# A change to a kernel

A Trainium2 kernel in raw Bass. Each change is traced through the code before it is run; then its result is given, and at the end why.

## The inputs

From the reference program:

~~~python
D_MODEL = 1024
BATCH = 1
SEQ = 512
DEPTH = 1
N_META = 16
BLOCK = 128
MLA_HEADS = 8
QK_NOPE = 64
QK_ROPE = 32
V_HEAD = 64
Q_LORA = 256
KV_LORA = 128
ROPE_THETA = 10000.0
MLA_WIDTH = MLA_HEADS * V_HEAD
CONV_CH = 512
CONV_K = 31
CONV_WIDTH = CONV_CH
MIX_WIDTH = MLA_WIDTH + CONV_WIDTH
IN_COLS = 2 * CONV_CH + Q_LORA + KV_LORA + QK_ROPE
N_KEYS = 128
N_EXPERTS = N_KEYS * N_KEYS
PEER_HEADS = 8
PEER_DK = 128
PEER_DK_HALF = PEER_DK // 2
PEER_TOPK = 16
PEER_CHUNK = 128
NORM_EPS = 1e-6
DEPTH_2 = 2
N_A_LAYERS = DEPTH_2 // 2
N_B_LAYERS = DEPTH_2 - N_A_LAYERS
CONV_WIDTH_2 = 3
FFN_HIDDEN = -(-8 * D_MODEL // (3 * 256)) * 256
N_HEADS = 16
N_KV_GROUPS = 4
HEADS_PER_GROUP = N_HEADS // N_KV_GROUPS
HEAD_DIM = 64
L_CMP = 32
D_CMP = 16
L_SLC = 64
N_SEL = 16
WINDOW = 512
CMP_HIDDEN = 256
Q_BLOCK = 64
N_KV_SETS = 6
RMS_EPS = 1e-5
NEG_INF = -1e30
FORCE_BONUS = 1e4
_drawn_inputs = setup_inputs
def setup_inputs(seed=0):
    out = dict(first_inputs(seed))
    for name, value in second_inputs(seed + 1).items():
        if name != "x":
            out[name + "_2"] = value
    return out
def setup_inputs(seed=0):
    import zlib
    import numpy as np
    out = dict(_drawn_inputs(seed))
    spreads = {}
    factors = {'g_q': 3.397,
     'b_conv_ln': 3.054,
     'g_out_attn': 3.25,
     'g_out_conv': 3.24,
     'g_ffn_norm': 7.147,
     'kv_norm_2': 8.0,
     'cmp_pe_k_2': 22.827,
     'cmp_pe_v_2': 60.604,
     'b_norm_2': 8.0,
     'f_norm_2': 3.506}
    for name, (base, spread) in spreads.items():
        noise = np.random.default_rng([zlib.crc32(name.encode()), seed]).standard_normal(out[name].shape)
        drawn = base * np.exp(spread * noise) if base else spread * noise
        out[name] = __import__('jax').numpy.asarray(drawn.astype(out[name].dtype))
    for name, factor in factors.items():
        out[name] = (out[name] * factor).astype(out[name].dtype)
    return out
~~~

## The kernel

This version passes the check below. Parts that the changes do not touch are left out, as marked.

~~~python
from contextlib import ExitStack
import numpy as np
import concourse.bass as bass
from concourse import mybir
F32 = mybir.dt.float32
F32R = mybir.dt.float32r
F16 = mybir.dt.float16
U32 = mybir.dt.uint32
ALU = mybir.AluOpType
ACT = mybir.ActivationFunctionType
AX = mybir.AxisListType.X
P = 128
D = 1024
DT = D // P
SEQ = 512
# ... lines 16 to 41 left out
HD = 64
# ... lines 43 to 71 left out
class Count:
# ... lines 73 to 77 left out
    def wait(self):
        self.eng.wait_ge(self.sem, self.n)
    def link(self, ins):
        self.step(ins)
        self.wait()
# ... lines 83 to 147 left out
class Feed:
    SLOTS = 3
    def __init__(self, nc, ctx, sb, parts):
        self.at = nc.sbuf_base
        self.buf = sb("w", [P, self.SLOTS, D])
        self.hi = sb("w_hi", [P, self.SLOTS, D], F32R)
        self.lo = sb("w_lo", [P, self.SLOTS, D], F32R)
# ... lines 155 to 212 left out
class SplitLinear:
    def __init__(self, st, slots, tiles, part, name="lin"):
        self.slots, self.tiles, self.ring = slots, tiles, part
        assert part.count >= len(tiles)
# ... lines 217 to 226 left out
    def run(self, pe, only=None):
        for n, x in enumerate(self.tiles):
# ... lines 229 to 249 left out
            for i, k in enumerate(x["ks"]):
# ... lines 251 to 253 left out
                for half, pair in enumerate(x["rhs"](k)):
                    mm = product(pe, self.slots[s][:, half, 0:pair[0].shape[-1]], (whi[:, c], wlo[:, c]), pair,
# ... lines 256 to 271 left out
class Split:
    def __init__(self, hi, lo):
        self.hi, self.lo = hi, lo
    def pair(self, *at):
        return self.hi[at], self.lo[at]
    def write_hi(self, dve, at, src):
        return dve.tensor_copy(self.hi[at], src)
    def write_lo(self, dve, at, src):
        return dve.tensor_tensor(self.lo[at], src, self.hi[at].bitcast(F32), ALU.subtract)
    def write_all(self, dve, own, src, n, there):
        for k in range(n + 1):
            if k:
                own.wait()
            if k < n:
                own.step(self.write_hi(dve, (slice(None), k), src[:, k, :]))
            if k:
                self.write_lo(dve, (slice(None), k - 1), src[:, k - 1, :]).then_inc(there, 1)
# ... lines 289 to 293 left out
class Norm:
# ... lines 295 to 350 left out
    def scale(self, dve, own, src, gain, split, out):
# ... lines 352 to 357 left out
        to, at = split
        for j in range(self.n + 2):
# ... lines 360 to 366 left out
            own.wait()
            if j >= 2:
                dve.nop().then_inc(out, 1)
# ... lines 370 to 407 left out
        self.after = like
# ... lines 409 to 457 left out
class Conv:
# ... lines 459 to 464 left out
    def run(self, dve, own, m, there=CT):
        for _ in range(m):
# ... lines 467 to 469 left out
            c = left[sum(self.taps) % len(left)]
# ... lines 471 to 488 left out
def front(kit, out):
    nc, t = kit.nc, kit.t
    with Stage(kit, "front") as st:
# ... lines 492 to 499 left out
        cqn = Split(st.sb("cq_hi", [P, 2, SEQ], F32R), st.sb("cq_lo", [P, 2, SEQ], F32R))
# ... lines 501 to 538 left out
        with nc.Block() as block:
# ... lines 540 to 555 left out
            def _(pe):
                def keys(c):
# ... lines 558 to 563 left out
                    for half in range(2):
                        mm = pe.matmul(ps[:, 6 + half, 0:HT], wkv[:, c * P:(c + 1) * P],
                                       ckv[:, half * HT:(half + 1) * HT], start=True, stop=True)
# ... lines 567 to 588 left out
            def _(act):
# ... lines 590 to 593 left out
                for key in order:
# ... lines 595 to 609 left out
                    elif kind == "q" and c < 2:
# ... lines 611 to 616 left out
                        act.nop().then_inc(free, 1)
# ... lines 618 to 622 left out
                    for what, c in beside.get(key, ()):
                        if what == "kv":
# ... lines 625 to 630 left out
                            act.nop().then_inc(kv_free, 1)
# ... lines 632 to 643 left out
            def _(dve):
                own = Count(dve, own_sem)
                dve.wait_ge(gains_in, 16)
                for j in range(DT + 1):
                    if j:
                        own.wait()
# ... lines 650 to 661 left out
                for key in order:
                    kind, c = key
                    if kind == "ckv":
# ... lines 665 to 667 left out
                        dve.nop().then_inc(free, 1)
                    elif kind == "cq":
# ... lines 670 to 672 left out
                        dve.nop().then_inc(free, 1)
# ... lines 674 to 677 left out
                    elif kind == "b":
# ... lines 679 to 685 left out
                        dve.nop().then_inc(free, 1)
                        if c == 0:
                            qn.variance(dve)
                    elif kind == "a":
# ... lines 690 to 693 left out
                        dve.nop().then_inc(free, 1)
# ... lines 695 to 701 left out
                    elif kind == "krope":
# ... lines 703 to 707 left out
                        own.wait()
                        dve.nop().then_inc(free, 1)
                        own.link(dve.tensor_tensor(rot[0:ROPE, 0, :], rot[0:ROPE, 0, :], rot[0:ROPE, 1, :], ALU.add))
                        dve.tensor_tensor(kr[:, :], rot[0:ROPE, 0, :], mix.rs[0:ROPE, :], ALU.mult).then_inc(kr_done, 1)
                    elif kind == "q" and c >= 2:
# ... lines 713 to 718 left out
                        own.wait()
                        dve.nop().then_inc(free, 1)
# ... lines 721 to 724 left out
                        own.wait()
                    if key in TAPS:
                        conv.run(dve, own, TAPS[key], there)
                own.wait()
class Attention:
    def __init__(self, st, items, s_slots, pt_slots, o_slots, pcols, flush, lag=2):
        self.items, self.st = items, st
# ... lines 732 to 737 left out
        n = len(items)
# ... lines 739 to 744 left out
        for i, it in enumerate(items):
            self.last[it["bank"]] = i
    def on_pe(self, pe, between=None):
        it, s, n_items = self.items, self.s, len(self.items)
# ... lines 749 to 782 left out
    def on_act(self, act, between=None):
        it, s, n_items = self.items, self.s, len(self.items)
        for n in range(n_items + self.lag + 1):
# ... lines 786 to 818 left out
            for b, i in self.last.items():
# ... lines 820 to 825 left out
    def on_dve(self, dve, between=None):
        it, s, n_items = self.items, self.s, len(self.items)
        own = Count(dve, s["steps"])
# ... lines 829 to 851 left out
def mla(kit, io):
    nc = kit.nc
    with Stage(kit, "mla") as st:
# ... lines 855 to 857 left out
        items = []
        off = 512 - NMETA
        for hp in range(HEADS // 2):
            for j in range(ST):
                for h in (2 * hp, 2 * hp + 1):
                    keys = (j + 1) * P
                    items.append(dict(
# ... lines 865 to 871 left out
        at = Attention(st, items, [flat[:, 0:1024], flat[:, 1024:2048]], [flat[:, 2048:2048 + 640]],
# ... lines 873 to 888 left out
        per_step = -(-(CK * CT - sum(conv.taps)) // conv_steps)
        first = conv_steps + 1
        with nc.Block() as block:
# ... lines 892 to 913 left out
            def _(act):
                def square(row):
                    act.wait_ge(at.s["flushed"], row + 1)
                    act.activation(squares[:, row, :], attn[:, row, :], ACT.Square).then_inc(rows_squared, 1)
                def silu():
                    for c in range(CT):
                        act.wait_ge(ln.out, c + 1)
                        act.activation(acc[:, c, :], acc[:, c, :], ACT.Silu, bias=kit.gain("b_conv_ln", c),
                                       scale=kit.gain("g_conv_ln", c)).then_inc(silu_done, 1)
                    cn.squares(act)
                steps = {first + 2: lambda: ln.squares(act), first + 6: lambda: ln.take_root(act), first + 8: silu,
                         first + 12: lambda: cn.take_root(act)}
                for row in range(CT - 1):
                    steps[8 * row + 7 + at.lag + 3] = lambda row=row: square(row)
                at.on_act(act, lambda n: steps[n]() if n in steps else None)
            @block.vector
            def _(dve):
                own, taps = Count(dve, own_sem), Count(dve, conv_sem)
                conv.new_stage()
                def centre():
                    dve.wait_ge(ln_sum, 1)
                    own.link(dve.tensor_scalar(mu[:, :], ps[:, 6, :], 1.0 / CC, None, ALU.mult))
                    for c in range(CT):
                        dve.tensor_tensor(acc[:, c, :], acc[:, c, :], mu[:, :], ALU.subtract).then_inc(centred, 1)
                    dve.wait_ge(centred, CT)
                def factor():
                    dve.wait_ge(cn.root, 1)
                    own.link(dve.reciprocal(cn.rs, cn.rs))
                steps = {first + 1: centre, first + 3: lambda: ln.sum_on_dve(dve), first + 5: lambda: ln.variance(dve),
                         first + 7: lambda: ln.finish(dve, own), first + 9: lambda: cn.sum_on_dve(dve),
                         first + 11: lambda: cn.variance(dve), first + 13: factor,
                         first + 14: lambda: cn.scale(dve, own, cn.src, cn.gain, None, cn.out)}
                def between(n):
                    if n < conv_steps:
                        conv.run(dve, taps, per_step)
                    if n == conv_steps:
                        taps.wait()
                        for c in range(1, CT):
                            if c > 1:
                                dve.wait_ge(conv_done, c - 1)
                            dve.tensor_tensor(total[:, :], total[:, :] if c > 1 else acc[:, 0, :], acc[:, c, :], ALU.add)\
                               .then_inc(conv_done, 1)
                    if n in steps:
                        steps[n]()
                at.on_dve(dve, between)
HB = 8
# ... lines 960 to 972 stand in the diff
    U0, V0 = 2 * DT, 2 * DT + NK
    with Stage(kit, "peer") as st:
        ps = st.banks()
        xn, idx4, gate4 = io["xn"], io["idx"], io["gate"]
        base = nc.sbuf_base
        slab = st.sb("slab", [P, 54816 // 4])
        def at(name, off, shape, dt=F32):
            return nc.alloc_sbuf_tensor_at(f"peer_{name}", shape, dt, offset=base + off)
        keys = at("keys", 0, [P, PH, NK])
        qT = at("qT", 4096, [P, PH, SEQ])
        sc = at("scores", 20480, [P, NS, NK])
        rest = at("rest", 28672, [P, NS, NK])
        sv = at("sv", 36864, [P, PH, 2, TOPK])
        si = at("si", 37888, [P, NS, TOPK], U32)
        sif = at("sif", 38912, [P, 2, TOPK, PH], F16)
        cand = at("cand", 39424, [P, PH, NCAND])
        tops = at("tops", 43008, [P, PH, TOPK])
        sel = at("sel", 43520, [P, PH, TOPK], U32)
        ab = at("ab", 39424, [P, 4, PH * TOPK], U32)
        abf = at("abf", 46080, [P, 4, PH * TOPK])
        second = at("second", 48128, [P, PH * TOPK])
        ab16 = at("ab16", 48640, [P, 2, TOPK, PH], F16)
        three = at("three", 49152, [P, 3, PH * TOPK])
        tot = at("tot", 50688, [P, PH])
        places = at("places", 50720, [P, TOPK, TOPK * PH], F16)
        left = rest[:, :, :].rearrange("p (h a) n -> p h (a n)", a=2)[:, :, 0:NCAND]
# ... lines 999 to 1010 stand in the diff
                               mine=at(f"chosen_here{g}", small, [P, 2, n], U32),
                               fold=at(f"fold{g}", small + 8 * n, [P, n])))
# ... lines 1013 to 1019 stand in the diff
        mix = Split(nc.alloc_sbuf_tensor_at("peer_mix_hi", [P, 2 * CT, SEQ], F32R, offset=shared),
                    nc.alloc_sbuf_tensor_at("peer_mix_lo", [P, 2 * CT, SEQ], F32R, offset=shared + 2 * CT * SEQ * 4))
        G_at = shared + 2 * NK * QB * 4
        G = nc.alloc_sbuf_tensor_at("peer_gathered", [P, ROWS, D], F32, offset=G_at)
        rows = nc.alloc_sbuf_tensor_at("peer_token_rows", [P, D], F32, offset=G_at)
        chosen = nc.alloc_sbuf_tensor_at("peer_chosen", [P, 2, PH * TOPK], U32, offset=G_at + 4 * D)
        for g, x in enumerate(groups):
            x["acc"] = nc.alloc_sbuf_tensor_at(f"peer_gather_sum{g}", [P, D], F32, offset=shared + g * D * 4)
        an_bufs = (at("an_sq", 4096, [P, 2, SEQ]), at("an_rs", 8192, [P, SEQ]), io["attn_sum"])
        otmp = at("o_tmp", 12288, [P, 2, SEQ])
        Gs = nc.alloc_sbuf_tensor_at("peer_gates_out", [P, 2, NK, QB], F32, offset=shared)
        O2 = nc.alloc_sbuf_tensor_at("peer_second_hot", [P, 2, HB, NK], F16, offset=io["mixT_at"])
        O1 = nc.alloc_sbuf_tensor_at("peer_first_hot", [P, 2, 2, HB, NK], F16, offset=io["mixT_at"] + 2 * HB * NK * 2)
        iota = st.sb("iota", [P, NK], F16)
        Ao = st.sb("act_out", [P, AS, SEQ])
        groups[0]["row"] = nc.alloc_sbuf_tensor_at("peer_row_here0", [P, D], F32, offset=io["mixT_at"] + 12288)
        for g, x in enumerate(groups[1:]):
            x["row"] = st.sb(f"row_here{g + 1}", [P, D])
        total = nc.alloc_sbuf_tensor_at("peer_fn_total", [P, SEQ], F32, offset=io["mixT_at"] + 12288)
        ntmp = nc.alloc_sbuf_tensor_at("peer_fn_tmp", [P, 2, SEQ], F32, offset=io["mixT_at"])
        a_dram = nc.dram_tensor("peer_act", (NK * P, DTOK), F32, kind="Internal").ap()
        g_dram = nc.dram_tensor("peer_gate", (NK // QUAD * P, DTOK * QUAD), F32, kind="Internal").ap()
        mix_high, mix_split, o_free = st.sem("mix_high"), st.sem("mix_split"), st.sem("o_free")
        keys_in, places_in = st.sem("keys_loaded"), st.sem("places_loaded")
        normed = st.sem("rows_normed")
        hsum = st.sem("residual_added")
        q_copied = st.sem("q_copied")
        scored = st.sem("scored")
        s_copied = st.sem("s_copied")
        s_used = st.sem("s_used")
        shifted = st.sem("shifted")
        exped = st.sem("exped")
        ready = st.sem("gates_ready")
        turned = st.sem("turned")
        taken = st.sem("turned_copied")
        hot = st.sem("hot_made")
        gated = st.sem("gates_summed")
        gcopied = st.sem("gates_copied")
        g_stored = [st.sem(f"gates_stored{i}") for i in range(2)]
        g_in = [st.sem(f"gates_in{i}") for i in range(2)]
        gelued = st.sem("gelued")
        a_stored = [st.sem(f"act_stored{i}") for i in range(AS)]
        a_in = [st.sem(f"act_in{i}") for i in range(AS)]
        weighed = st.sem("weighed")
        w_hi, w_lo = st.sem("w_rounded"), st.sem("w_split")
        odone = st.sem("second_done")
        oadded = st.sem("second_added")
        own_sem = st.sem("vector_steps")
        experts_known = st.sem("experts_known")
        rows_turned = st.sem("rows_turned")
        rows_copied = st.sem("rows_copied")
        spread = st.sem("tokens_spread")
        fetched = [st.sem(f"expert_rows_in{i}") for i in range(ROWS)]
        row_used = st.sem("expert_rows_used")
        dotted = st.sem("dots_done")
        dots_gelued = st.sem("dots_gelued")
        summed = st.sem("gathered_sum_done")
        fn = Late(st, "fn", kit.real, DT, EPS1, lambda j: kit.gain("g_ffn_norm", j), ps[:, 4, :],
                  need=(hsum, lambda j: j + 1), bufs=(Ao[:, 0:2, :], Ao[:, 2, :], total))
        an = Late(st, "an", lambda j: io["mixT"][:, j, :], CT, EPS1, lambda j: kit.gain("g_out_attn", j), ps[:, 5, :],
                  bufs=an_bufs)
        ORDER = list(range(CT, 2 * CT)) + list(range(CT))
        PAIRS = (0, 2, 6)
        def output(n):
            def by(pe, whi, wlo):
                at = PAIRS[n % 3]
                if n >= 3:
                    pe.wait_ge(o_free, n - 2)
                for x, k in enumerate(ORDER):
                    pe.wait_ge(mix_split, x + 1)
                    c = slice(k * P, (k + 1) * P)
                    mm = product(pe, ps[:, at + x // CT, :], (whi[:, c], wlo[:, c]), mix.pair(slice(None), k),
                                 x % CT == 0, x % CT == CT - 1)
                return mm
            return by
        tiles = [tile(("o", n), by=output(n)) for n in range(DT)]
        tiles += [tile(("q", n), lambda k: [raw.pair(slice(None), k)], need=(fn.split, lambda k: k + 1))
                  for n in range(DT)]
        lin = SplitLinear(st, one_bank_slots(ps, 6, 2) + one_bank_slots(ps, 0, 2), tiles, kit.part("peer"))
        PER = HB // 4
        TURN = Q_WEIGHTS + 1
        blocks, START, of_route = [], [], []
        for r, j in enumerate(ROUTE):
            START.append(Q_WEIGHTS * r + len(blocks))
            mine = list(range(j * P, min((j + 1) * P, DTOK), HB))
            of_route.append(range(len(blocks), len(blocks) + len(mine)))
            blocks += mine
        n_blocks, per_slice = len(blocks), QB // HB
        n_slices = n_blocks // per_slice
        score_tile, turn_tile, block_tile = {}, {}, {}
        for r in range(ST):
            for half in range(2):
                score_tile[max(START[r] - 4, 0) + half] = (r, half)
# ... lines 1113 to 1118 stand in the diff
        SHARES = STEPS - EARLY + 3
        def second_step(n):
            return n - SHARES - 1 if 0 <= n - SHARES - 1 < STEPS else None
        with nc.Block() as block:
            @block.sync
            def _(sp):
                sp.dma_start(keys[:, :, :], t["peer_keys"].rearrange("p (h n) -> p h n", h=PH)).then_inc(keys_in, 16)
                sp.dma_start(iota[:, :], t["c_iota"]).then_inc(places_in, 16)
                lin.ring.load_to(sp, U0 + 3)
                sp.wait_ge(q_copied, DT)
                sp.dma_start(places[:, :, :], t["c_places"].rearrange("p (a n) -> p a n", a=TOPK)).then_inc(places_in, 16)
                lin.ring.load_to(sp, U0 + 5)
                stored = 0
                def load_gates(q):
                    if q >= 2:
                        sp.wait_ge(weighed, QUAD * (q - 1))
                    sp.dma_start(GQ[:, q % 2, :, :, :].rearrange("p j i t -> p (j i t)"),
                                 g_dram[q * P:(q + 1) * P, :]).then_inc(g_in[q % 2], 16)
                def load_act(n):
                    if n >= AS:
                        sp.wait_ge(weighed, n - AS + 1)
                    sp.dma_start(A[:, n % AS, 0:DTOK], a_dram[n * P:(n + 1) * P, :]).then_inc(a_in[n % AS], 16)
                for c in range(NK + 1):
                    lin.ring.load_to(sp, U0 + c + 6)
                    if c:
                        n = c - 1
                        sp.wait_ge(gelued, n + 1)
                        sp.dma_start(a_dram[n * P:(n + 1) * P, :], Ao[:, n % AS, 0:DTOK]).then_inc(a_stored[n % AS], 16)
                    if c == TURN + 3:
                        sp.wait_ge(experts_known, 2)
                        sp.wait_ge(rows_copied, 1)
                        for x in groups:
                            n, t0 = x["n"], x["first"] - (SEQ - P)
                            for e in range(x["rep"]):
                                sp.dma_start(x["mine"][e * n:(e + 1) * n, :, :],
                                             chosen[t0:t0 + n, :, e * n:(e + 1) * n]).then_inc(spread, 16)
                                sp.dma_start(x["row"][e * n:(e + 1) * n, :], rows[t0:t0 + n, :]).then_inc(spread, 16)
                    b = block_tile.get(c - 1)
                    if b is not None and (b + 1) % per_slice == 0:
                        s = b // per_slice
                        sp.wait_ge(gcopied, PER * (b + 1))
                        sp.dma_start(g_dram.rearrange("(q p) (j x) -> p q j x", p=P, j=DTOK // QB)[:, :, blocks[b] // QB, :],
                                     Gs[:, s % 2, :, :].rearrange("p (q i) t -> p q (i t)", i=QUAD))\
                            .then_inc(g_stored[s % 2], 16)
                    if c == NK - 6:
                        for i in range(2):
                            sp.wait_ge(g_stored[i], 16 * len(range(i, n_slices, 2)))
                        for q in range(2):
                            load_gates(q)
                        for n in range(AS):
                            sp.wait_ge(a_stored[n], 16)
                            load_act(n)
                for i in range(AS):
                    sp.wait_ge(a_stored[i], 16 * len(range(i, NK, AS)))
                for n in range(AS, NK):
                    load_act(n)
                    if n % QUAD == QUAD - 2 and 2 <= n // QUAD + 1 < NK // QUAD:
                        load_gates(n // QUAD + 1)
                    lin.ring.load_to(sp, V0 + n)
                lin.ring.load_to(sp, V0 + NK + 3)
            @block.gpsimd
            def _(pool):
                def fetch(s, table):
                    if s >= ROWS:
                        pool.wait_ge(row_used, s - ROWS + 1)
                    x = group_of[s % STEPS]
                    here, at0 = x["mine"], s % STEPS - x["s0"]
                    pool.indirect_dma_start(G[:, s % ROWS, :], None, table,
                                            bass.IndirectOffsetOnAxis(here[:, 0, at0:at0 + 1], 0))\
                        .then_inc(fetched[s % ROWS], 16)
                pool.wait_ge(an.squared, 1)
                pool.tensor_tensor(an.total[:, :], an.total[:, :], an.sq[:, 0, :], ALU.add).then_inc(an.added, CT)
                lin.ring.split_to(pool, 3)
                for n in range(DT):
                    lin.ring.split_to(pool, n + 4)
                    fn.on_pool(pool, n, n + 1)
                lin.ring.split_to(pool, U0 + 2)
                pool.wait_ge(spread, n_spread)
                for s in range(2 * STEPS):
                    fetch(s, t["peer_u"] if s < STEPS else t["peer_v"])
            @block.tensor
            def _(pe):
                lin.run(pe, lambda n: n < 1)
                an.on_pe(pe)
                lin.run(pe, lambda n: 1 <= n < DT)
                pe.wait_ge(o_free, DT - 2)
                lin.run(pe, lambda n: DT <= n < DT + 2)
                fn.on_pe(pe)
                pe.wait_ge(o_free, DT - 1)
                lin.run(pe, lambda n: n >= DT + 2)
                pe.wait_ge(keys_in, 16)
                pe.wait_ge(q_copied, DT)
# ... lines 1211 to 1217 stand in the diff
                        mm = pe.matmul(ps[:, 4 + h // 4, (h % 4) * NK:(h % 4 + 1) * NK],
                                       qT[lo:lo + P // 2, h, j * P:(j + 1) * P], keys[lo:lo + P // 2, h, :],
                                       start=True, stop=True)
                    mm.then_inc(scored, 1)
                def turn(j):
                    pe.wait_ge(ready, j + 1)
                    if j:
                        pe.wait_ge(taken, 4 * j)
                    for i in range(3):
                        mm = pe.transpose(ps[:, 6, i * P:(i + 1) * P], three[:, i, :], kit.ident[:, :])
# ... lines 1228 to 1234 stand in the diff
                        mm = pe.matmul(to, xn.lo[:, k, last].bitcast(F32), kit.ident[:, :], start=False, stop=True)
                    mm.then_inc(rows_turned, 1)
                def gate_block(b):
                    pe.wait_ge(hot, 3 * (b + 1))
                    for i in range(HB):
                        m = PER * b + i // 4
                        if i % 4 == 0 and m >= 2:
                            pe.wait_ge(gcopied, m - 1)
                        for piece in range(2):
                            mm = pe.matmul(ps[:, 2 + m % 2, (i % 4) * NK:(i % 4 + 1) * NK], O2[:, b % 2, i, :],
                                           O1[:, b % 2, piece, i, :], start=(piece == 0), stop=(piece == 1))
                        if i % 4 == 3:
                            mm.then_inc(gated, 1)
                for c in range(NK):
                    if c in score_tile:
                        score(*score_tile[c])
                    if c in turn_tile:
                        turn(turn_tile[c])
                        if turn_tile[c] == 0:
                            token_rows()
                    if c in block_tile:
                        gate_block(block_tile[c])
                    whi, wlo = lin.ring.take(pe, U0 + c)
                    if c == 0:
                        pe.wait_ge(normed, DT)
                    if c >= 2:
                        pe.wait_ge(gelued, c - 1)
                    for k in range(DT):
                        p = slice(k * P, (k + 1) * P)
                        mm = product(pe, ps[:, c % 2, 0:DTOK], (whi[:, p], wlo[:, p]),
                                     xn.pair(slice(None), k, slice(0, DTOK)), k == 0, k == DT - 1)
                    mm.then_inc(lin.done, 1)
                pe.wait_ge(gelued, NK)
                pe.wait_ge(gcopied, DTOK // 4)
                pe.wait_ge(rows_copied, 1)
                pe.wait_ge(taken, 4 * ST)
                for n in range(NK):
                    whi, wlo = lin.ring.take(pe, V0 + n)
                    pe.wait_ge(w_lo, n + 1)
                    if n == NK - 1:
                        pe.wait_ge(summed, 1)
                    for d in range(DT):
                        p = slice(d * P, (d + 1) * P)
                        mm = product(pe, ps[:, d, 0:DTOK], (whi[:, p], wlo[:, p]),
                                     Ws.pair(slice(None), n % WS, slice(0, DTOK)), n == 0, n == NK - 1)
                        if n == NK - 1:
                            if d == DT - 1:
                                mm.then_inc(lin.done, 1)
                            for x in groups:
# ... lines 1284 to 1289 left out
            def _(act):
# ... lines 1291 to 1304 left out
                def keep_scores(j, half):
                    act.wait_ge(scored, 2 * j + half + 1)
                    if j:
                        act.wait_ge(s_used, j)
                    for i in range(2):
                        act.activation(sc[:, :, :].rearrange("p (h a) n -> p h a n", a=2)[:, 4 * i:4 * i + 4, half, :],
                                       ps[:, 4 + i, :].rearrange("p (h n) -> p h n", h=4), ACT.Copy).then_inc(s_copied, 1)
# ... lines 1312 to 1320 left out
                for c in range(NK):
                    if c in score_tile:
                        keep_scores(*score_tile[c])
# ... lines 1324 to 1333 left out
                    if c >= AS:
                        act.wait_ge(a_stored[c % AS], 16 * (c // AS))
                    lin.ring.done_by(act, U0 + c + 1)
                    act.activation(Ao[:, c % AS, 0:DTOK], ps[:, c % 2, 0:DTOK], ACT.Gelu).then_inc(gelued, 1)
                lin.ring.round_to(act, V0 + SHARES)
                act.wait_ge(dotted, 1)
# ... lines 1340 to 1342 left out
            def _(dve):
# ... lines 1344 to 1369 left out
                for n in range(DT):
# ... lines 1371 to 1373 left out
                    dve.nop().then_inc(free, 1)
# ... lines 1375 to 1380 left out
                def hots(b):
# ... lines 1382 to 1393 left out
                    own.wait()
# ... lines 1395 to 1401 left out
                def first(s):
# ... lines 1403 to 1406 left out
                    own.wait()
                    dve.nop().then_inc(row_used, 1)
                dotted_to = [0]
                def early():
                    if dotted_to[0] == 0:
                        dve.wait_ge(spread, n_spread)
                    if dotted_to[0] < EARLY:
                        first(dotted_to[0])
                        dotted_to[0] += 1
                for r, j in enumerate(ROUTE):
                    dve.wait_ge(s_copied, 4 * (r + 1))
# ... lines 1418 to 1421 left out
                    own.wait()
# ... lines 1423 to 1428 left out
                    own.wait()
                    dve.nop().then_inc(s_used, 1)
# ... lines 1431 to 1434 left out
                    own.wait()
# ... lines 1436 to 1440 left out
                    own.wait()
# ... lines 1442 to 1449 left out
                    own.wait()
                    for h in range(PH):
                        own.step(dve.max(tops[:, h, 0:8], cand[:, h, :]))
                    own.wait()
# ... lines 1454 to 1457 left out
                    own.wait()
# ... lines 1459 to 1461 left out
                    own.wait()
# ... lines 1463 to 1466 left out
                    own.wait()
# ... lines 1468 to 1473 left out
                    own.wait()
# ... lines 1475 to 1478 left out
                    own.wait()
# ... lines 1480 to 1490 left out
                    own.wait()
# ... lines 1492 to 1496 left out
                    own.wait()
# ... lines 1498 to 1503 left out
                    own.link(dve.reciprocal(tot[:, :], tot[:, :]))
                    dve.scalar_tensor_tensor(
                        out=three[:, 2, :].rearrange("p (k h) -> p h k", h=PH), in0=tops[:, :, :], scalar=GSCALE,
                        in1=tot[:, :].unsqueeze(2).to_broadcast([P, PH, TOPK]), op0=ALU.mult, op1=ALU.mult)\
                        .then_inc(ready, 1)
                    dve.wait_ge(ready, r + 1)
                    if r == 0:
                        dve.scalar_tensor_tensor(out=chosen[:, 0, :], in0=three[:, 0, :], scalar=float(NK), in1=three[:, 1, :],
                                                 op0=ALU.mult, op1=ALU.add).then_inc(experts_known, 1)
                        dve.tensor_copy(chosen[:, 1, :].bitcast(F32), three[:, 2, :]).then_inc(experts_known, 1)
                        dve.wait_ge(experts_known, 2)
                    dve.wait_ge(turned, r + 1)
                    def fourfold(i):
                        return ps[:, 6, i * P:(i + 1) * P].unsqueeze(2).to_broadcast([P, P, DUP])
                    for i in range(2):
                        dve.tensor_copy(idx4[:, i, :, :], fourfold(i)).then_inc(taken, 1)
                    dve.tensor_copy(gate4[:, 0, :, :], fourfold(2)).then_inc(taken, 1)
                    dve.wait_ge(taken, 4 * r + 3)
                    dve.tensor_tensor(gate4[:, 1, :, :], fourfold(2), gate4[:, 0, :, :], ALU.subtract).then_inc(taken, 1)
                    dve.wait_ge(taken, 4 * r + 4)
                    for b in of_route[r]:
                        weights()
                        hots(b)
                        if r:
                            early()
                dve.wait_ge(turned, ST)
                for x in groups:
                    n = x["n"]
                    own.link(dve.tensor_tensor(x["fold"][:, :], kit.ident[:, 0:n], kit.ident[:, n:2 * n], ALU.add))
                    for e in range(2, x["rep"]):
                        own.link(dve.tensor_tensor(x["fold"][:, :], x["fold"][:, :], kit.ident[:, e * n:(e + 1) * n], ALU.add))
                def second_of(s):
                    u = STEPS + s
                    x = group_of[s]
                    acc = x["acc"]
                    dve.wait_ge(fetched[u % ROWS], 16 * (u // ROWS + 1))
                    own.wait()
                    if s == x["s0"]:
                        ins = dve.tensor_scalar(acc[:, :], G[:, u % ROWS, :], share[:, s:s + 1], None, ALU.mult)
                    else:
                        ins = dve.scalar_tensor_tensor(out=acc[:, :], in0=G[:, u % ROWS, :], scalar=share[:, s:s + 1],
                                                       in1=acc[:, :], op0=ALU.mult, op1=ALU.add)
                    own.step(ins)
                    own.wait()
                    dve.nop().then_inc(row_used, 1)
                while ahead[0] < NK - 2:
                    weights()
# ... lines 1551 to 1556 stand in the diff
                    dve.wait_ge(g_in[q % 2], 16 * (q // 2 + 1))
                    x = Wf[:, n % 2, 0:DTOK]
                    if n >= 2:
                        dve.wait_ge(w_lo, n - 1)
                    dve.scalar_tensor_tensor(out=x.rearrange("p (j t) -> p j t", t=QB), in0=GQ[:, q % 2, :, i, :],
                                             scalar=1.0 / GSCALE, in1=A[:, n % AS, 0:DTOK].rearrange("p (j t) -> p j t", t=QB),
                                             op0=ALU.mult, op1=ALU.mult).then_inc(weighed, 1)
                    if first_step(n) is not None:
                        first(first_step(n))
                        if first_step(n) == STEPS - 1:
                            own.wait()
                            dve.nop().then_inc(dotted, 1)
                    if n == SHARES:
                        dve.wait_ge(dots_gelued, 1)
                        for group in groups:
                            at0 = slice(group["s0"], group["s0"] + group["n"])
                            own.step(dve.scalar_tensor_tensor(out=share[:, at0], in0=dots[:, at0], scalar=1.0 / GSCALE,
                                                              in1=group["mine"][:, 1, :].bitcast(F32), op0=ALU.mult, op1=ALU.mult))
                    if second_step(n) is not None:
                        second_of(second_step(n))
                        if second_step(n) == STEPS - 1:
                            dve.nop().then_inc(summed, 1)
                    if n >= WS:
                        lin.ring.done_by(dve, V0 + n - WS + 1)
                    lin.ring.split_to(dve, V0 + n + 1)
                    dve.wait_ge(weighed, n + 1)
                    Ws.write_hi(dve, (slice(None), n % WS, slice(0, DTOK)), x).then_inc(w_hi, 1)
                    dve.wait_ge(w_hi, n + 1)
                    Ws.write_lo(dve, (slice(None), n % WS, slice(0, DTOK)), x).then_inc(w_lo, 1)
                lin.ring.split_to(dve, V0 + NK + 2)
                for d in range(DT):
                    dve.wait_ge(odone, d + 1)
                    dve.tensor_tensor(kit.real(d), kit.real(d), ps[:, d, :], ALU.add).then_inc(oadded, 1)
                dve.wait_ge(oadded, DT)
def short(kit):
    nc, t = kit.nc, kit.t
    with Stage(kit, "short") as st:
        ps = st.banks()
        hn = Split(st.sb("hn_hi", [P, DT, SEQ], F32R), st.sb("hn_lo", [P, DT, SEQ], F32R))
        cbuf = st.sb("c", [P, 2, SEQ])
        cv = st.sb("cv", [P, 2, 2 + SEQ])
        u = Split(st.sb("u_hi", [P, DT, SEQ], F32R), st.sb("u_lo", [P, DT, SEQ], F32R))
        um = st.sb("u", [P, 2, SEQ])
        both = st.sb("gains", [P, DT])
        vc = st.sb("vc", [P, 2, SEQ])
        bu = st.sb("bu", [P, 2, SEQ])
        scale1, scale2 = st.sb("scale1", [P, SEQ]), st.sb("scale2", [P, SEQ])
# ... lines 1604 to 1616 left out
        with nc.Block() as block:
# ... lines 1618 to 1639 left out
            def _(act):
# ... lines 1641 to 1652 left out
                for i in range(DT):
# ... lines 1654 to 1658 left out
                    act.nop().then_inc(free, 1)
                lin.ring.round_to(act, len(tiles) + 2)
            @block.vector
            def _(dve):
# ... lines 1663 to 1679 left out
                for i in range(DT):
# ... lines 1681 to 1683 left out
                    dve.nop().then_inc(free, 1)
# ... lines 1685 to 1694 left out
                    dve.nop().then_inc(free, 1)
# ... lines 1696 to 1698 left out
                for n in range(DT):
# ... lines 1700 to 1704 left out
                    dve.nop().then_inc(free, 1)
def ffn(kit, layer, final=None):
    nc, t = kit.nc, kit.t
    with Stage(kit, f"ffn{layer}") as st:
        ps = st.banks()
        hn = Split(st.sb("hn_hi", [P, DT, SEQ], F32R), st.sb("hn_lo", [P, DT, SEQ], F32R))
# ... lines 1711 to 1714 left out
        mid = Split(st.sb("mid_hi", [P, FT, SEQ], F32R), st.sb("mid_lo", [P, FT, SEQ], F32R))
# ... lines 1716 to 1733 left out
        with nc.Block() as block:
# ... lines 1735 to 1774 left out
            def _(dve):
# ... lines 1776 to 1778 left out
                for i in range(FT):
# ... lines 1780 to 1784 left out
                    dve.nop().then_inc(free, 1)
# ... lines 1786 to 1790 left out
                    dve.nop().then_inc(free, 1)
# ... lines 1792 to 1799 left out
                for n in range(DT):
# ... lines 1801 to 1803 left out
                    dve.nop().then_inc(free, 1)
                if last is not None:
                    last.on_dve(dve, own)
def nsa_in(kit, io):
    nc, t = kit.nc, kit.t
    with Stage(kit, "nsain") as st:
        ps = st.banks()
        hn = Split(st.sb("hn_hi", [P, DT, SEQ], F32R), st.sb("hn_lo", [P, DT, SEQ], F32R))
# ... lines 1812 to 1828 left out
        def values(i):
            def by(pe, whi, wlo):
# ... lines 1831 to 1833 left out
                for half in range(2):
                    k, c = 2 * i + half, slice(half * SEQ, (half + 1) * SEQ)
# ... lines 1836 to 1863 left out
        with nc.Block() as block:
# ... lines 1865 to 1990 left out
            def _(dve):
# ... lines 1992 to 1999 left out
                for kind in range(2):
                    for n in range(2):
                        slot, free = lin.arrived(dve, ("k", 2 * kind + n))
                        for e in range(2):
                            g, half = 2 * n + e, slice(e * HD, (e + 1) * HD)
                            own.step(dve.tensor_tensor(raw[0:HD, g, :], slot[half, 0, :], rs[half, :], ALU.mult))
                            own.step(dve.tensor_tensor(raw[HD:P, g, 0:SEQ - 1], slot[half, 0, 1:SEQ], rs[half, 1:SEQ], ALU.mult))
                        own.wait()
                        dve.nop().then_inc(free, 1)
# ... lines 2009 to 2017 left out
                    own.wait()
                    dve.nop().then_inc(x_made, 1)
                for n in range(4, 8):
                    slot, free = lin.arrived(dve, ("k", n))
                    for e in range(2):
                        half = slice(e * HD, (e + 1) * HD)
                        dve.tensor_tensor(io["kT"][0:HD, (n - 4) // 2, 2 * (n % 2) + e, :], slot[half, 0, :], rs[half, :], ALU.mult)\
                           .then_inc(k_out, 1)
                    dve.wait_ge(k_out, 2 * (n - 3))
                    dve.nop().then_inc(free, 1)
# ... lines 2028 to 2031 left out
                for n in range(DT):
                    slot, free = lin.arrived(dve, ("q", n))
                    for e in range(2):
                        half = slice(e * HD, (e + 1) * HD)
                        dve.scalar_tensor_tensor(out=io["qT"][0:HD, 2 * n + e, :], in0=slot[half, 0, :], scalar=-HD ** -0.5,
                                                 in1=rs[half, :], op0=ALU.mult, op1=ALU.mult).then_inc(q_out, 1)
                    dve.wait_ge(q_out, 2 * (n + 1))
                    dve.nop().then_inc(free, 1)
# ... lines 2040 to 2056 left out
def nsa(kit, io):
    nc, t = kit.nc, kit.t
    with Stage(kit, "nsa") as st:
# ... lines 2060 to 2064 left out
        q2 = Split(HeadPairs([nc.alloc_sbuf_tensor_at(f"nsa_q_hi{i}", [R, 2, SEQ], F32R, offset=places[i])
# ... lines 2066 to 2068 left out
        kc2 = Split(st.sb("kc_hi", [R, NG, KC], F32R), st.sb("kc_lo", [R, NG, KC], F32R))
        vc2 = Split(nc.alloc_sbuf_tensor_at("nsa_vc_hi", [P, HPG, NG * HD], F32R, offset=places[NH // 2]),
# ... lines 2071 to 2078 left out
        pt = Split(st.sb("pt_hi", [P, XS, SEQ], F32R), st.sb("pt_lo", [P, XS, SEQ], F32R))
        ptc = Split(st.sb("ptc_hi", [P, SEQ], F32R), st.sb("ptc_lo", [P, SEQ], F32R))
# ... lines 2081 to 2098 left out
        segs_to = [sum(segs[:n + 1]) for n in range(n_units)]
        exps = [0 if h is None else len(SEGMENTS[i]) for g, h, i in units]
        exps_to = [sum(exps[:n + 1]) for n in range(n_units)]
        ones = [0 if h is None else 1 for g, h, i in units]
        plain_to = [sum(ones[:n + 1]) for n in range(n_units)]
        maxes = [0 if h is None else (1 if i == 2 else len(SEGMENTS[i])) for g, h, i in units]
        maxes_to = [sum(maxes[:n + 1]) for n in range(n_units)]
# ... lines 2106 to 2118 left out
        with nc.Block() as block:
# ... lines 2120 to 2281 left out
            def _(dve):
# ... lines 2283 to 2292 left out
                dve.nop().then_inc(lo_first, 2)
# ... lines 2294 to 2344 left out
                for s in range(n_units + TL_ + 2):
                    if s < n_units:
                        reduce(s)
                    if s == 1:
                        dve.wait_ge(mask_in, 16)
                        for a in range(HPG):
                            own.link(dve.tensor_scalar(vc2.hi[:, a, :], io["vc"][:, :], mask4[:, a:a + 1], None, ALU.mult))
                            dve.nop().then_inc(vc_made, 1)
# ... lines 2353 to 2359 left out
def nsa_out(kit, io):
    nc, t = kit.nc, kit.t
    with Stage(kit, "nsaout") as st:
        ps = st.banks()
        attn = Split(st.sb("attn_hi", [P, DT, SEQ], F32R), st.sb("attn_lo", [P, DT, SEQ], F32R))
# ... lines 2365 to 2369 left out
        with nc.Block() as block:
# ... lines 2371 to 2383 left out
            def _(dve):
                own = Count(dve, own_sem)
                attn.write_all(dve, own, io["attnT"], DT, split)
                for n in range(DT):
# ... lines 2388 to 2390 left out
                    dve.nop().then_inc(free, 1)
def build_program(nc, t, out, dump=None, upto=99):
    with ExitStack() as ctx:
# ... lines 2394 to 2399 left out
        with ExitStack() as late:
            sb = Lined(nc, late)
            xh, xl = sb("xn_hi", [P, DT, TL], F32R), sb("xn_lo", [P, DT, TL], F32R)
            io = {"hn": Split(xh[:, :, 0:T1], xl[:, :, 0:T1]),
                  "idx_at": nc.sbuf_base, "idx": sb("idx", [P, 2, P, DUP], F16), "gate": sb("gate", [P, 2, P, DUP], F16)}
            io["attn_sum"] = nc.alloc_sbuf_tensor_at("attn_sum", [P, SEQ], F32, offset=io["idx_at"])
            io["xn"] = Split(io["hn"].hi[:, :, 0:SEQ], io["hn"].lo[:, :, 0:SEQ])
# ... lines 2407 to 2431 left out
        with ExitStack() as qkv:
# ... lines 2433 to 2438 left out
            io["k2"] = Split(sb("k_hi", [HD + 2, 2, NG, SEQ], F32R),
                             nc.alloc_sbuf_tensor_at("nsa_k_lo", [HD + 2, 2, NG, SEQ], F32R, offset=io["kT_at"]))
            io["v2"] = Split(sb("v_hi", [P, ST, 2 * NG * HD], F32R),
# ... lines 2442 to 2538 left out
def kernel(**inputs):
# ... lines 2540 to 2542 left out
    laid = lay_out({k: np.asarray(v) for k, v in inputs.items()})
    laid.update(constants())
    arrays, aps = {}, {}
    for name, a in laid.items():
# ... lines 2547 to 2553 left out
~~~

## The check

Each version is built for the chip and then run in the instruction-level simulator with its race detector on. The run must end, and the outputs must be finite and agree with the reference within bounds. A version can fail by a data race, a semaphore race, a deadlock, NaN or inf, wrong values, a read of memory that it has not written, or a refusal by the build. The simulator fills memory that was never written with NaN and refuses most reads of bytes that still belong to an earlier tile. The race detector takes semaphore waits and drains, with what follows from them, as order. Queue order serves between TensorE's matmuls and transposes, except in the row-tile case below; on another engine it does not order a compute instruction's write after an earlier compute instruction's read, whatever the distance. It also counts as data races, when nothing orders them, two engines on one PSUM bank and 32-partition quadrant, reads included; two matmuls from different row tiles of one tiling mode into one bank and quadrant; and two Pool instructions in which different Q7 cores both read or both write the same 16 partitions, the cores being counted from each operand's start partition. A wait on an engine's compute instruction covers its earlier compute instructions. Most reads of SBUF or PSUM bytes last written under another tensor's name are refused, padding included.

## Change 1, to the kernel above

~~~diff
--- before.py
+++ after.py
@@ -960,13 +960,13 @@
 QB = 16
 QUAD = 8
 DUP = 4
-GROUPS = ((64, 448), (32, 416))
+GROUPS = ((64, 448),)
 STEPS = sum(n for n, first in GROUPS)
 DTOK = SEQ - STEPS
 ROWS = 4
 ROUTE = (3, 0, 1, 2)
 Q_WEIGHTS = 15
-EARLY = 76
+EARLY = 64
 def peer(kit, io):
     nc, t = kit.nc, kit.t
     NS = 2 * PH
@@ -999,12 +999,12 @@
         eq = at("eq", 28672, [P, 2, TOPK, TOPK * PH], F16)
         raw = Split(at("raw_hi", 20480, [P, DT, SEQ], F32R), at("raw_lo", 36864, [P, DT, SEQ], F32R))
         GQ = at("gates", 0, [P, 2, DTOK // QB, QUAD, QB])
-        Wf = at("w", 26624, [P, 2, SEQ])
+        Wf = at("w", 28672, [P, 2, SEQ])
         WS = 3
-        Ws = Split(at("w_hi", 30720, [P, WS, SEQ], F32R), at("w_lo", 36864, [P, WS, SEQ], F32R))
+        Ws = Split(at("w_hi", 32768, [P, WS, SEQ], F32R), at("w_lo", 38912, [P, WS, SEQ], F32R))
         AS = 3
-        A = at("act_in", 46080, [P, AS, SEQ])
-        groups, small = [], 44032
+        A = at("act_in", 47104, [P, AS, SEQ])
+        groups, small = [], 45056
         for g, (n, first) in enumerate(GROUPS):
             s0 = sum(m for m, _ in GROUPS[:g])
             groups.append(dict(n=n, first=first, s0=s0, rep=P // n,
@@ -1013,7 +1013,7 @@
             small += 12 * n
         dots = at("dots", small, [P, STEPS])
         share = at("shares", small + 4 * STEPS, [P, STEPS])
-        assert small + 8 * STEPS <= 46080 and 2 * DTOK * QUAD * 4 <= 26624
+        assert small + 8 * STEPS <= 47104 and 2 * DTOK * QUAD * 4 <= 28672
         group_of = [g for g in groups for _ in range(g["n"])]
         shared = nc.sbuf_base
         room = st.sb("room", [P, 2 * CT * SEQ * 2])
@@ -1113,6 +1113,7 @@
             turn_tile[START[r] + TURN] = r
             for i, b in enumerate(of_route[r]):
                 block_tile[START[r] + TURN + 1 + i] = b
+        scored_first = sum(c <= TURN and half == 0 for c, (r, half) in score_tile.items())
         n_spread = 32 * sum(x["rep"] for x in groups)
         def first_step(n):
             return EARLY + n if EARLY + n < STEPS else None
@@ -1211,7 +1212,7 @@
                 def score(r, half):
                     j = ROUTE[r]
                     pe.wait_ge(s_copied, 4 * r + 2 * half)
-                    if r == 2:
+                    if r == scored_first:
                         pe.wait_ge(rows_copied, 1)
                     for h in range(PH):
                         lo = half * (P // 2)
@@ -1228,7 +1229,7 @@
                     mm.then_inc(turned, 1)
                 def token_rows():
                     last = slice(SEQ - P, SEQ)
-                    pe.wait_ge(s_copied, 8)
+                    pe.wait_ge(s_copied, 4 * scored_first)
                     for k in range(DT):
                         to = ps[:, 4 + k // 4, (k % 4) * P:(k % 4 + 1) * P]
                         pe.matmul(to, xn.hi[:, k, last].bitcast(F32), kit.ident[:, :], start=True, stop=False)
@@ -1551,6 +1552,9 @@
                     for _ in range(2):
                         early()
                 assert dotted_to[0] == EARLY
+                if EARLY == STEPS:
+                    own.wait()
+                    dve.nop().then_inc(dotted, 1)
                 for n in range(NK):
                     q, i = divmod(n, QUAD)
                     dve.wait_ge(a_in[n % AS], 16 * (n // AS + 1))
~~~

### Trace

1. Hunks in diff order.
   - GROUPS becomes one group (64, 448). STEPS goes 96 → 64, DTOK 416 → 448, EARLY 76 → 64.
   - Slab offsets: `Wf` 28672, `w_hi` 32768, `w_lo` 38912, `A` 47104, and `small` starts at 45056. The assert limits move with them.
   - `scored_first` is new. It feeds the `rows_copied` wait in `score` and the `s_copied` wait in `token_rows`, on PSUM banks 4 and 5.
   - Vector gains `own.wait()` and a `dotted` nop before the last loop when EARLY == STEPS.

2. Slab bytes.
   - `GQ` is 2·28·8·16·4 = 28672, so 0..28672.
   - `Wf` ends at 32768. `w_hi` adds 3·2048 and ends at 38912. `w_lo` ends at 45056.
   - `mine` 45056..45568, `fold` ..45824, `dots` ..46080, `share` ..46336.
   - `A` 47104..53248, inside the slab of 54816.
   - The asserts give 45824 + 512 = 46336 ≤ 47104, and 28672 ≤ 28672. The late buffers do not overlap each other.

3. Do any of them hit a selection buffer that is still live? `mine` is filled at c = 19 and `dots` from route 1 on, while Vector still runs the selection. Tenants nearby are `tops` 43008..43520, `sel` ..44032 and `abf` 46080..48128. `mine`, `fold` and `dots` lie in 45056..46080, the free hole, and `dots` ends exactly where `abf` begins. `share` overlaps `abf`, but it is written only at n = 3 of the last loop. By then the last route has passed `dve.wait_ge(ready, r + 1)`, which comes after every read of `abf`.

4. `GQ` and `A` cover keys, qT, scores, three and places. They load at c == NK - 6 = 122, after sp waits `g_stored[i]` for every slice. A stored slice needs `gcopied`, then `gated`, then `hot`, so all routes are finished. `w_lo` now covers `tops` and `sel`. The last read of `tops` is the `three[:, 2, :]` write, whose `ready` increment Vector awaits. That region is safe.

5. Schedule of blocks. Route 3 gives range(384, 448, 8) = 8 blocks, the others 16 each, 56 in total and 28 slices.
   - START = 0, 23, 54, 85.
   - Score tiles 0,1; 19,20; 50,51; 81,82.
   - Turn tiles 16, 39, 70, 101.
   - Block tiles 17..24, 40..55, 71..86, 102..117. No key collides.
   - The last slice is stored at c = 118, before 122. Slice index blocks[b]//16 is at most 27, and `g_dram` has j = 28.
   - PE waits `gcopied` ≥ DTOK // 4 = 112, which is 2·56.

6. `scored_first`: tiles with c <= 16 and half 0 are only c = 0, so it is 1. In the old schedule START[1] = 19 put route 1 at 15 and 16, giving 2, which equals the old constants 2 and 8. Now `token_rows` at c = 16 waits `s_copied` ≥ 4, which scalar reaches with route 0 halves 0 and 1. Had it stayed at 8 it would hang. At c = 19 `score(1, 0)` waits `rows_copied` ≥ 1 before it overwrites banks 4 and 5. Is half 1 of route 0 read out before token rows land? Yes: four increments cover both halves and both banks.

7. Can the wait at c = 19 close a cycle? The instruction that copies the rows is in left-out lines. Scalar would have to copy them before `keep_scores(1, 0)` in its iteration 19, since that call waits `scored` ≥ 3. sp at c == TURN + 3 = 19 first waits `gelued` ≥ 19 and then `rows_copied`; this suggests a copy by iteration 18 or so, but the line cannot be seen. No printed line puts it later. This remains a residual risk, not a finding.

8. Vector against PE in route 0. Fifteen weights precede the turn, then one per block. At block i PE stands at c = 17 + i with tile 16 + i done, and the added blocks keep that one-to-one pace. After 8 blocks Vector has 23 weights and waits `s_copied` ≥ 8, which needs PE at c = 20, while tiles up to 24 would be split if two were ready beforehand by `split_to(pool, U0 + 2)`. `s_used` = 1 was given inside route 0, so scalar's `keep_scores` is not held by Vector.

9. Early dots. Routes 1 to 3 call `early` 48 times. Weights stand at 60 + 56 = 116, assuming `ahead` starts at 0 (the old numbers fit: 60 + 52 = 112, 14 trips, 48 + 28 = 76). Ten trips of two remain, so 68 calls are on offer and the guard stops at 64. The assert holds.

10. `dotted`. `first_step(n)` gives 64 + n < 64, never true, so the loop never increments it. The new nop does so once, after `own.wait()` covers the last dot. Scalar's `act.wait_ge(dotted, 1)` is met by one increment only. Without it scalar would hang.

11. SHARES = 64 - 64 + 3 = 3. Scalar rounds to V0 + 3 and then waits `dotted`, already on its way. Vector at n = 0, 1, 2 splits V0, V0+1, V0+2, all rounded before that wait. At n = 3 it waits `dots_gelued`, with nothing owed to scalar. `second_step` runs for n = 4..67 and `summed` comes at n = 67, before PE's wait at n = 127.

12. `acc` now gets its first write at n = 4, over `Gs`. Are the stores out of `Gs` finished? Vector has waited `g_in`, whose loads sp issued after the full `g_stored` counts. The Trainium skill's DMA page says the full increment means the data has landed, so the store has read its source. Step s = 0 uses `tensor_scalar`, a write without reading `acc`.

13. Gather. `rep` = 2, `t0` = 64, so chosen[64:128] fills both halves of `mine` and rows[64:128] both halves of `row`. Four DMAs give 64 = `n_spread` = 32·2. Pool fetches 128 times, group index s % 64. Slot waits: u = 64 needs fetched[0] ≥ 16·17 = 272, its 17th fetch. Fetch 64 waits `row_used` ≥ 61, given by the early dots. The index columns stay intact, since `w_lo` stops at 45056.

14. `fold` is ident[:, 0:64] + ident[:, 64:128], and range(2, 2) is empty, which sums both halves per token. Tokens 448..511 are columns disjoint from 0:448, and all 512 are covered. Matmul width 448 fits one bank. The closing matmuls per group are left out; their first and n come from the group.

15. Weighing. Slab layout, counts and thresholds agree, and each place that depended on two groups or the old timing was adapted. The riskiest new access is `score(1, 0)` over banks 4 and 5 after the token rows, closed by `if r == scored_first: pe.wait_ge(rows_copied, 1)`. The remaining doubt is the unseen position of scalar's row copy. The forecast is a pass.

Verdict before the run: it passes the check (chance of passing: 83 in 100).

### Result

The version passed the check. It also gave the right result on a Trainium2 chip.

## Why change 1 passed

A near version deadlocked:

~~~text
DeadlockException: Deadlock detected!
simulate(): machine quiescent with 53 timeline(s) still parked — deadlock:
  core 0 I-12961: parked on SemWait { wait: SyncWait { sync_type: semaphore, id: 149, ant_name: Some("peer_rows_turned"), wait_mode: sem_ge_imm, wait_value: Some(1), wait_reg: None }, receive_overhead_ns: 8 }
  core 0 I-14726: parked on SemWait { wait: SyncWait { sync_type: semaphore, id: 109, ant_name: Some("w_rounded"), wait_mode: sem_ge_imm, wait_value: Some(52), wait_reg: None }, receive_overhead_ns: 7 }
[cut]
~~~

From that version to this one:

~~~diff
--- before.py
+++ after.py
@@ -1114,4 +1114,5 @@
             for i, b in enumerate(of_route[r]):
                 block_tile[START[r] + TURN + 1 + i] = b
+        scored_first = sum(c <= TURN and half == 0 for c, (r, half) in score_tile.items())
         n_spread = 32 * sum(x["rep"] for x in groups)
         def first_step(n):
@@ -1212,5 +1213,5 @@
                     j = ROUTE[r]
                     pe.wait_ge(s_copied, 4 * r + 2 * half)
-                    if r == 2:
+                    if r == scored_first:
                         pe.wait_ge(rows_copied, 1)
                     for h in range(PH):
@@ -1229,5 +1230,5 @@
                 def token_rows():
                     last = slice(SEQ - P, SEQ)
-                    pe.wait_ge(s_copied, 8)
+                    pe.wait_ge(s_copied, 4 * scored_first)
                     for k in range(DT):
                         to = ps[:, 4 + k // 4, (k % 4) * P:(k % 4 + 1) * P]
@@ -1552,4 +1553,7 @@
                         early()
                 assert dotted_to[0] == EARLY
+                if EARLY == STEPS:
+                    own.wait()
+                    dve.nop().then_inc(dotted, 1)
                 for n in range(NK):
                     q, i = divmod(n, QUAD)
~~~

The fragile place is the token-row transpose. Group (64, 448) gives route 0 eight blocks instead of four, so `START[1]` is 15 + 8 = 23 and route 1 is scored at c = 19 and 20, after the turn at c = 16. When `token_rows` runs, only route 0's two halves are scored, so `s_copied` can reach 4 and no more. `pe.wait_ge(s_copied, 4 * scored_first)` asks for exactly 4. The near version asked for 8. The tensor queue then stops before its own `score(1, 0)`, and `mm.then_inc(rows_turned, 1)` never issues. The message shows this: I-12961 is parked on `peer_rows_turned` at 1, likely scalar's row copy. Why the wait on `w_rounded` for 52 is listed is not explained by the printed text.

In the first kernel START[1] was 19, so route 1 was scored at 15 and 16 and 8 could be met.

Two further lines matter (not run separately). `if r == scored_first` puts the `rows_copied` wait before `score(1, 0)` rewrites banks 4 and 5. The added `dotted` nop replaces an increment that the last loop no longer makes when EARLY == STEPS; without it `act.wait_ge(dotted, 1)` is never met. The deciding rule, that a wait is never met when the increments it still lacks depend on instructions behind it on its own queue, comes from the code.

The trace in hindsight. The forecast was right. Step 6 decided it: `scored_first` is 1, and "Had it stayed at 8 it would hang" is what the near run did. Step 10 closed the missing `dotted` increment as well. The recount agrees: blocks 8 + 16 + 16 + 16 = 56, weights 60 + 56 = 116, 68 early calls offered for 64, and `share` ending at 46336.

Step 7 rested on scalar's left-out row copy; the pass settles that no cycle forms there. Step 8 rested on the left-out `weights` and on pool's two tiles split ahead, step 9 on `ahead` starting at 0, and step 14 on the left-out closing matmuls. The pass settles these too.

To carry over. When a size change shifts a statically computed schedule, recompute which producers precede each literal semaphore threshold on the same queue, and check that a loop which becomes empty did not hold the only increment of a semaphore.
